# A change to a kernel

A Trainium2 kernel in Tile. Each change is traced through the code before it is run; then its result is given, and at the end why.

## The inputs

From the reference program:

~~~python
D_MODEL = 1024
BATCH = 1
SEQ = 512
DEPTH = 2
HEAD_DIM = 64
ROPE_THETA = 10000.0
RMS_EPS = 1e-6
NEG_INF = -1e30
FORCE_SCORE = 1e9
BAND_BLK = 128
DIL_GROUPS = ((128, 1), (512, 4), (2048, 16))
A_GROUPS = len(DIL_GROUPS)
A_HEADS = 4
A_WIDTH = A_GROUPS * A_HEADS * HEAD_DIM
A_OUT = A_HEADS * HEAD_DIM
NSA_HEADS = 8
NSA_KV = 2
NSA_REP = NSA_HEADS // NSA_KV
NSA_Q_WIDTH = NSA_HEADS * HEAD_DIM
NSA_KV_WIDTH = NSA_KV * HEAD_DIM
NSA_BRANCHES = 3
CMP_LEN = 32
CMP_STRIDE = 16
CMP_HID = 256
SEL_LEN = 64
SEL_TOPK = 16
SEL_QBLK = 64
WIN_LEN = 512
D_FF = 2816
CONV_W = 3
N_MOD = 6
IN_SIZES = (A_WIDTH, A_WIDTH, A_WIDTH, NSA_Q_WIDTH,
            NSA_KV_WIDTH, NSA_KV_WIDTH, NSA_KV_WIDTH, NSA_KV_WIDTH, NSA_KV_WIDTH, NSA_KV_WIDTH,
            NSA_HEADS * NSA_BRANCHES, D_MODEL, D_MODEL)
N_IN = sum(IN_SIZES)
kernel_name = 'hybrid_dilated_nsa_convffn_adaln_block'
_drawn_inputs = setup_inputs
def setup_inputs(seed: int = 0) -> dict:
    key = jax.random.key(seed)
    ks = jax.random.split(key, 24)
    f32 = jnp.float32
    D = D_MODEL
    def nrm(k, shape, std):
        return jax.random.normal(k, shape, f32) * std
    return {
        'x': nrm(ks[0], (BATCH, SEQ, D), 1.0),
        'c': nrm(ks[1], (BATCH, D), 1.0),
        'norm1_g': 1.0 + nrm(ks[2], (DEPTH, D), 0.02),
        'norm2_g': 1.0 + nrm(ks[3], (DEPTH, D), 0.02),
        'final_g': 1.0 + nrm(ks[4], (D,), 0.02),
        'w_mod': nrm(ks[5], (DEPTH, D, N_MOD * D), 0.5 * D ** -0.5),
        'b_mod': nrm(ks[6], (DEPTH, N_MOD * D), 0.01),
        'w_in': nrm(ks[7], (DEPTH, D, N_IN), D ** -0.5),
        'cmp_pe_k': nrm(ks[8], (DEPTH, CMP_LEN, HEAD_DIM), 0.1),
        'cmp_pe_v': nrm(ks[9], (DEPTH, CMP_LEN, HEAD_DIM), 0.1),
        'cmp_w1_k': nrm(ks[10], (DEPTH, CMP_LEN * HEAD_DIM, CMP_HID), (CMP_LEN * HEAD_DIM) ** -0.5),
        'cmp_w2_k': nrm(ks[11], (DEPTH, CMP_HID, HEAD_DIM), CMP_HID ** -0.5),
        'cmp_w1_v': nrm(ks[12], (DEPTH, CMP_LEN * HEAD_DIM, CMP_HID), (CMP_LEN * HEAD_DIM) ** -0.5),
        'cmp_w2_v': nrm(ks[13], (DEPTH, CMP_HID, HEAD_DIM), CMP_HID ** -0.5),
        'w_br_a': nrm(ks[14], (DEPTH, A_OUT, D), A_OUT ** -0.5),
        'w_br_b': nrm(ks[15], (DEPTH, NSA_Q_WIDTH, D), NSA_Q_WIDTH ** -0.5),
        'w_out': nrm(ks[16], (DEPTH, D, D), D ** -0.5),
        'w_up': nrm(ks[17], (DEPTH, D, 2 * D_FF), D ** -0.5),
        'conv_w': nrm(ks[18], (DEPTH, CONV_W, 2 * D_FF), 0.5),
        'conv_b': nrm(ks[19], (DEPTH, 2 * D_FF), 0.01),
        'w_down': nrm(ks[20], (DEPTH, D_FF, D), D_FF ** -0.5),
    }
def setup_inputs(seed=0):
    import zlib
    import numpy as np
    out = dict(_drawn_inputs(seed))
    spreads = {}
    factors = {'norm1_g': 8.0,
     'norm2_g': 8.0,
     'final_g': 2.875,
     'b_mod': 6.003,
     'cmp_pe_k': 8.0,
     'cmp_pe_v': 7.875,
     'cmp_w1_k': 4.229,
     'cmp_w2_k': 4.299,
     'conv_b': 8.0}
    for name, (base, spread) in spreads.items():
        noise = np.random.default_rng([zlib.crc32(name.encode()), seed]).standard_normal(out[name].shape)
        drawn = base * np.exp(spread * noise) if base else spread * noise
        out[name] = jnp.asarray(drawn.astype(out[name].dtype))
    for name, factor in factors.items():
        out[name] = (out[name] * factor).astype(out[name].dtype)
    return out
~~~

## The kernel

This version passes the check below. Parts that the changes do not touch are left out, as marked.

~~~python
from contextlib import ExitStack, contextmanager
import numpy as np
import concourse.bass as bass
import concourse.tile as tile
from concourse import mybir
from concourse._compat import with_exitstack
F32 = mybir.dt.float32
F32R = mybir.dt.float32r
AF = mybir.ActivationFunctionType
ALU = mybir.AluOpType
AX = mybir.AxisListType
P = 128
S = 512
D = 1024
NB = S // P
KD = D // P
DEPTH = 2
HD = 64
DFF = 2816
NF = DFF // P
NU = 2 * NF
NCMP = 31
NEG = -1e30
EPS = 1e-6
C_TRI = 0
C_G0 = C_TRI + 512
C_G2 = C_G0 + 256
C_CM = C_G2 + P
C_VAL = C_CM + 4 * 32
C_COSN = C_VAL + 4
C_SINN = C_COSN + 256
C_COSP = C_SINN + 256
C_SINP = C_COSP + 256
C_END = C_SINP + 256
def shape_constants():
    t = np.zeros((P, C_END), np.float32)
    q = np.arange(P)[:, None]
    k = np.arange(P)[None, :]
    tri = np.where(k <= q, 0.0, NEG)
    t[:, C_TRI + 384:C_TRI + 512] = tri
    t[:, C_G0:C_G0 + P] = np.where(k >= q, 0.0, NEG)
    t[:, C_G0 + P:C_G0 + 2 * P] = tri
    t[:, C_G2:C_G2 + P] = np.where((k <= q) & ((q - k) % 4 == 0), 0.0, NEG)
    n = np.arange(32)
    for b in range(NB):
        tok = b * P + np.arange(P)
        ok = (16 * n[None, :] + 31 <= tok[:, None]) & (n[None, :] < NCMP)
        t[:, C_CM + 32 * b:C_CM + 32 * b + 32] = np.where(ok, 0.0, NEG)
        t[:, C_VAL + b] = ok.any(1)
    inv = (np.float32(1.0) / (np.float32(10000.0) ** (np.arange(0, HD, 2, dtype=np.float32) / np.float32(HD)))).astype(np.float32)
    ang = np.arange(S, dtype=np.float32)[:, None] * inv[None, :]
    cos, sin = np.cos(ang).astype(np.float32), np.sin(ang).astype(np.float32)
    cos2 = np.concatenate([cos, cos], 1)
    sin2 = np.concatenate([-sin, sin], 1)
    for src, nat, per in ((cos2, C_COSN, C_COSP), (sin2, C_SINN, C_SINP)):
        t[:, nat:nat + 256] = src.reshape(NB, P, HD).transpose(1, 0, 2).reshape(P, 256)
        t[:, per:per + 256] = src.reshape(P, NB, HD).reshape(P, 256)
    idn = np.concatenate([np.eye(P), np.ones((P, P))], 1).astype(np.float32)
    return {"consts": t, "idn": idn}
def together(*gens):
    gens = list(gens)
    while gens:
        for g in list(gens):
            if next(g, gens) is gens:
                gens.remove(g)
class Trunk:
    KEEP = dict(st=3, wh=2, wl=2, h=16, tmp=3)
    SLOTS = {
        "Y": dict(o=8, dq=12),
        "AT": dict(a=18, v=4, p=8, pt=4, dk=6, cst=1, kch=1, kcl=1, z32=1, sig=1, sall=2, sw=2, sz=1, stN=1, stP=1,
                   s16=4, hid=1, hidT=1, zv=1, w2=1, vc=1, den=8, nm=8),
        "ME": dict(yy=22, m=16, gate=2),
        "FF": dict(act=44, gate=2, wr=16),
        "ST": dict(macc=4, ms=16),
    }
    WIDE = ("wr", "ms", "macc")
    PBUFS = dict(mm=4, at=4)
    def __init__(self, ctx, tc, io, dbg=None):
        self.tc, self.nc, self.io, self.dbg = tc, tc.nc, io, dbg or {}
        self.keep = ctx.enter_context(tc.tile_pool(name="keep", bufs=1, side="right"))
        self.ps = ctx.enter_context(tc.tile_pool(name="ps", bufs=1, space=bass.MemoryType.PSUM))
        self.dr = ctx.enter_context(tc.tile_pool(name="dr", bufs=1, space=bass.MemoryType.DRAM))
        self.tags = {}
        self.n = 0
    @contextmanager
    def scope(self, name):
        with self.tc.tile_pool(name=name, bufs=1, side="left", reuse_waits="tile") as pool:
            old = dict(self.tags)
            for tag, n in self.SLOTS[name].items():
                self.tags[tag] = (pool, n // 2 if tag in self.WIDE else n)
            yield
            self.tags = old
    def t(self, tag, shape, dt=F32, bufs=None):
        self.n += 1
        pool, n = self.tags.get(tag, (self.keep, bufs or self.KEEP.get(tag)))
        return pool.tile(shape, dt, tag=tag, name=f"{tag}_{self.n}", bufs=n)
    def pt(self, tag, shape=None):
        self.n += 1
        return self.ps.tile(shape or [P, 512], F32, tag=tag, name=f"p{tag}_{self.n}", bufs=self.PBUFS[tag])
    def dump(self, name, ap):
        if name in self.dbg:
            self.nc.sync.dma_start(self.dbg[name], ap)
    def load_x(self, b, half):
        self.x[b, half] = self.t("h", [P, 512])
        self.nc.sync.dma_start(self.x[b, half], self.xd[b * P:(b + 1) * P, half * 512:half * 512 + 512])
    def setup(self):
        nc, io = self.nc, self.io
# ... lines 108 to 119 left out
        for b in range(NB):
            for half in range(2):
                self.load_x(b, half)
        p0 = self.pt("at")
        nc.tensor.transpose(p0[:, 0:KD], crow, self.ident[0:KD, 0:KD])
        cc = self.t("cc", [P, KD], bufs=1)
# ... lines 126 to 129 left out
        nc.vector.scalar_tensor_tensor(th, th, 1.0, cc, op0=ALU.add, op1=ALU.mult)
        nc.vector.tensor_scalar(self.sc, th, 0.5, None, op0=ALU.mult)
        self.nhalf = self.t("nhalf", [P, 1], bufs=1)
        nc.vector.memset(self.nhalf, -0.5)
        p1 = self.pt("at")
        nc.tensor.transpose(p1[:, 0:P], rows[:, 0, :], self.ident)
        vc = self.t("veccol", [P, P], bufs=1)
        nc.vector.tensor_copy(vc, p1[:, 0:P])
        self.bmc = lambda l, g, k, n: vc[:, l * 48 + g * KD + k:l * 48 + g * KD + k + n]
        self.ngc = lambda l, which, k, n: vc[:, 96 + 16 * which + 8 * l + k:96 + 16 * which + 8 * l + k + n]
    def setup_late(self):
        nc, io = self.nc, self.io
        rows = self.t("st", [P, 5, P])
        off = {}
        for i, name in enumerate(("cmp_pe_k", "cmp_pe_v")):
            o = off[name] = 32 * i
            nc.sync.dma_start(rows[o:o + 32, 0, :], io[name].rearrange("l (a b) d -> (l a) (b d)", b=2))
            half = io[name].rearrange("l (a b) d -> (l a) b d", b=2)
            nc.sync.dma_start(rows[o:o + 32, 1, 0:64], half[:, 1, :])
            nc.sync.dma_start(rows[o:o + 32, 1, 64:128], half[:, 0, :])
        cw = io["conv_w"].rearrange("l w (k p) -> (l w k) p", p=P)
        cb = io["conv_b"].rearrange("l (k p) -> (l k) p", p=P)
# ... lines 152 to 155 left out
        cols = self.t("cols", [P, 128 + 352], bufs=1)
        p1 = self.pt("at")
        nc.tensor.transpose(p1[:, 0:64], rows[0:64, 0, :], self.ident[0:64, 0:64])
        nc.tensor.transpose(p1[:, 64:128], rows[0:64, 1, :], self.ident[0:64, 0:64])
        p2 = self.pt("at")
        nc.tensor.transpose(p2[:, 0:128], rows[:, 2, :], self.ident)
        nc.tensor.transpose(p2[:, 128:256], rows[:, 3, :], self.ident)
        nc.tensor.transpose(p2[:, 256:352], rows[0:96, 4, :], self.ident[0:96, 0:96])
        nc.vector.tensor_copy(cols[:, 0:128], p1[:, 0:128])
        nc.vector.tensor_copy(cols[:, 128:480], p2[:, 0:352])
        self.pec = lambda s, l: cols[:, off["cmp_pe_" + s] + 16 * l:off["cmp_pe_" + s] + 16 * l + 16]
        self.pesw = lambda s, l: cols[:, 64 + off["cmp_pe_" + s] + 16 * l:64 + off["cmp_pe_" + s] + 16 * l + 16]
        self.cwc = lambda l, w, k: cols[:, 128 + (l * 3 + w) * NU + k:128 + (l * 3 + w) * NU + k + 1]
        self.cbc = lambda l, k: cols[:, 128 + 264 + l * NU + k:128 + 264 + l * NU + k + 1]
    def mod_part(self, l, g, c0, n, tags):
        nc, io = self.nc, self.io
        acc = self.t(tags[0], [P, n])
        nk = min(KD, 1024 // n) if tags[1] in self.WIDE else 1
        for k0 in range(0, KD, nk):
            w = self.t(tags[1], [P, nk, n])
            nc.sync.dma_start(w, io["w_mod"][l, k0 * P:(k0 + nk) * P, g * D + c0:g * D + c0 + n].rearrange("(k p) c -> p k c", p=P))
            for k in range(k0, k0 + nk):
                if k == 0:
                    nc.vector.tensor_scalar(acc, w[:, 0], self.sc[:, 0:1], None, op0=ALU.mult)
                else:
                    nc.vector.scalar_tensor_tensor(acc, w[:, k - k0], self.sc[:, k:k + 1], acc, op0=ALU.mult, op1=ALU.add)
        p = self.pt("at")
        for j in range(n // P):
            nc.tensor.matmul(p[:, j:j + 1], acc[:, j * P:(j + 1) * P], self.ones[:, 0:1], start=True, stop=True)
        return p[:, 0:n // P], self.bmc(l, g, c0 // P, n // P)
    def mod_affine(self, l, which, AB, c0, n, tags):
        nc = self.nc
        A, B = AB
        s = slice(c0 // P, (c0 + n) // P)
        p, b = self.mod_part(l, 3 * which + 1, c0, n, tags)
        nc.vector.tensor_tensor(A[:, s], p, b, op=ALU.add)
        nc.vector.scalar_tensor_tensor(A[:, s], A[:, s], 1.0, self.ngc(l, which, c0 // P, n // P), op0=ALU.add, op1=ALU.mult)
        p, b = self.mod_part(l, 3 * which, c0, n, tags)
        nc.vector.tensor_tensor(B[:, s], p, b, op=ALU.add)
    def new_AB(self):
        return self.t("modA", [P, KD], bufs=3), self.t("modB", [P, KD], bufs=3)
    def mod_gate(self, l, which, n, tags):
        nc = self.nc
        row = self.dr.tile([D], F32, tag="gd", name=f"gd{l}{which}", bufs=2)
        gc = self.t("gcol", [P, KD], bufs=2)
        for c0 in range(0, D, n):
            p, b = self.mod_part(l, 3 * which + 2, c0, n, tags)
            nc.vector.tensor_tensor(gc[:, c0 // P:(c0 + n) // P], p, b, op=ALU.add)
        nc.sync.dma_start(row.rearrange("(k p) -> p k", p=P), gc)
        return row
    def row_bc(self, row):
        out = []
        for half in range(2):
            g = self.t("gate", [P, 512])
            self.nc.sync.dma_start(g, row[half * 512:half * 512 + 512].partition_broadcast(P))
            out.append(g)
        return out
    def rstd(self, b):
        nc = self.nc
        ss = self.t("ss", [P, 2], bufs=4)
        for half in range(2):
            junk = self.t("tmp", [P, 512])
            nc.scalar.activation(junk, self.x[b, half], AF.Square, accum_out=ss[:, half:half + 1])
        nc.vector.tensor_tensor(ss[:, 0:1], ss[:, 0:1], ss[:, 1:2], op=ALU.add)
        nc.vector.tensor_scalar(ss[:, 0:1], ss[:, 0:1], 1.0 / D, EPS, op0=ALU.mult, op1=ALU.add)
        r = self.t("rs", [P, 1], bufs=4)
        nc.gpsimd.tensor_tensor(r, ss[:, 0:1], self.nhalf, op=ALU.pow)
        return r
    def norm_rows(self, blocks, tag):
        out = []
        for b in blocks:
            r = self.rstd(b)
            xn = []
            for half in range(2):
                t = self.t(tag, [P, 512])
                self.nc.vector.tensor_scalar(t, self.x[b, half], r, None, op0=ALU.mult)
                xn.append(t)
            out.append(xn)
        return out
    def norm_chunk(self, xn, k, b0, AB, HL):
        nc = self.nc
        n = len(xn) * P
        c = slice(b0 * P, b0 * P + n)
        p = self.pt("at")[:, 0:n]
        for b in range(len(xn)):
            nc.tensor.transpose(p[:, b * P:(b + 1) * P], xn[b][k // 4][:, (k % 4) * P:(k % 4 + 1) * P], self.ident)
        hh, hl = HL[0][k], HL[1][k]
        A, B = AB[0][:, k:k + 1], AB[1][:, k:k + 1]
        f = self.t("tmp", [P, S])[:, 0:n]
        nc.scalar.activation(hh[:, c], p, AF.Identity, scale=A, bias=B)
        nc.vector.tensor_scalar(f, p, A, B, op0=ALU.mult, op1=ALU.add)
        (nc.gpsimd if k % 2 else nc.vector).tensor_tensor(hl[:, c], f, hh[:, c].bitcast(F32), op=ALU.subtract)
    def new_H(self):
        H = ([], [])
        for k in range(KD):
            for x in H:
                x.append(self.t("h", [P, S], F32R))
        return H
    def norm(self, AB, tag):
        xn = self.norm_rows((0, 1), tag)
        H = self.new_H()
        for k in range(6):
            self.norm_chunk(xn, k, 0, AB, H)
        xm = self.norm_rows((2, 3), tag)
        for k in (6, 7):
            self.norm_chunk(xn, k, 0, AB, H)
        for k in range(KD):
            self.norm_chunk(xm, k, 2, AB, H)
        return H
    def split(self, st, shape, tags=("wh", "wl")):
        hi = self.t(tags[0], shape, F32R)
        lo = self.t(tags[1], shape, F32R)
        self.nc.scalar.activation(hi, st, AF.Copy)
        self.nc.vector.tensor_sub(lo, st, hi.bitcast(F32))
        return hi, lo
    def w_tok(self, src, k0, nk, segs, N, tags=("wh", "wl")):
        st = self.t("st", [P, nk, N])
        off = 0
        for c0, c1 in segs:
            self.nc.sync.dma_start(st[:, :, off:off + c1 - c0],
                                   src[k0 * P:(k0 + nk) * P, c0:c1].rearrange("(k p) c -> p k c", p=P))
            off += c1 - c0
        return self.split(st, [P, nk, N], tags)
    def mm3(self, out, sh, sl, mh, ml, first, last):
        nc = self.nc
        nc.tensor.matmul(out, sh, mh, start=first, stop=False)
        nc.tensor.matmul(out, sh, ml, start=False, stop=False)
        nc.tensor.matmul(out, sl, mh, start=False, stop=last)
    def proj_steps(self, src, segs, H, evac, perm=False, tags="mm", resident=0, rtag=None):
        N = sum(b - a for a, b in segs)
        ps = [self.pt(tags) for _ in range(NB)]
        nk = len(H[0])
        def mm(b, k, w, e):
            s = slice(b, S, 4) if perm else slice(b * P, (b + 1) * P)
            self.mm3(ps[b][:, :N], H[0][k][:, s], H[1][k][:, s], w[0][:, e, :], w[1][:, e, :], k == 0, k == nk - 1)
        for k0 in range(0, nk - resident, 2):
            w = self.w_tok(src, k0, 2, segs, N)
            for k in (k0, k0 + 1):
                for b in range(NB):
                    mm(b, k, w, k - k0)
            yield
        if resident:
            r = 2 if rtag in self.WIDE else 1
            ws = [self.w_tok(src, k0, r, segs, N, (rtag, rtag)) for k0 in range(nk - resident, nk, r)]
            for bs in ((0, 1), (2, 3)):
                for k in range(nk - resident, nk):
                    for b in bs:
                        mm(b, k, ws[(k - nk + resident) // r], k % r)
                for b in bs:
                    evac(b, ps[b])
        else:
            for b in range(NB):
                evac(b, ps[b])
        yield
    def proj_tok(self, *args, **kw):
        for _ in self.proj_steps(*args, **kw):
            pass
    def proj_feat(self, src, c0, H, out):
        wh, wl = self.w_tok(src, 0, KD, [(c0, c0 + P)], P)
        for k in range(KD):
            self.mm3f(out, wh[:, k], wl[:, k], H[0][k], H[1][k], k == 0, k == KD - 1)
    def proj_feat_halves(self, src, cols, H, tags):
        ws = [self.w_tok(src, 0, KD, [(c0, c0 + P)], P, tags) for c0 in cols]
        ps = [self.pt("mm") for _ in cols]
        for half in range(2):
            s = slice(half * 256, half * 256 + 256)
            for (wh, wl), p in zip(ws, ps):
                for k in range(KD):
                    self.mm3f(p[:, s], wh[:, k], wl[:, k], H[0][k][:, s], H[1][k][:, s], k == 0, k == KD - 1)
        return ps
    def mm3f(self, out, wh, wl, hh, hl, first, last):
        nc = self.nc
        nc.tensor.matmul(out, wh, hh, start=first, stop=False)
        nc.tensor.matmul(out, wh, hl, start=False, stop=False)
        nc.tensor.matmul(out, wl, hh, start=False, stop=last)
    def rope_terms(self, a, m, src, cosc, sinc, b, nh):
        nc = self.nc
        co = self.cst[:, cosc + b * HD:cosc + (b + 1) * HD]
        si = self.cst[:, sinc + b * HD:sinc + (b + 1) * HD]
        s4 = src.rearrange("p (h u f) -> p h u f", u=2, f=32)
        si4 = si.rearrange("p (u f) -> p u f", u=2)[:, None, :, :].to_broadcast([P, nh, 2, 32])
        nc.vector.tensor_tensor(m.rearrange("p (h u f) -> p h u f", u=2, f=32), s4[:, :, ::-1, :], si4, op=ALU.mult)
        co3 = co[:, None, :].to_broadcast([P, nh, HD])
        nc.vector.tensor_tensor(a.rearrange("p (h f) -> p h f", f=HD), src.rearrange("p (h f) -> p h f", f=HD), co3, op=ALU.mult)
    def qs_pair(self, blocks, tag):
        nc = self.nc
        p = self.pt("at")
        for b in range(NB):
            nc.tensor.transpose(p[:, b * P:(b + 1) * P], blocks[b], self.ident)
        out = []
        for h in range(2):
# ... lines 347 to 349 left out
            nc.vector.tensor_sub(o[z, :], p[a, :], o[a, :].bitcast(F32))
            out.append(o)
        return out
    def k_dup(self, blocks, tag):
        nc = self.nc
        p = self.pt("at")
        for b in range(NB):
            nc.tensor.transpose(p[:, b * P:(b + 1) * P], blocks[b].rearrange("p u d -> p (u d)"), self.ident)
        kh = self.t(tag, [P, S], F32R)
        kl = self.t(tag, [P, S], F32R)
        nc.scalar.activation(kh, p, AF.Copy)
        nc.vector.tensor_sub(kl, p, kh.bitcast(F32))
        return kh, kl
    def softmax_rows(self, ps, mask, pout, negm, den):
        nc = self.nc
        nc.vector.tensor_tensor_reduce(out=pout, in0=ps, in1=mask, scale=-0.125, scalar=3e38, op0=ALU.add, op1=ALU.min,
                                       accum_out=negm)
        nc.scalar.activation(pout, pout, AF.Exp, bias=negm, scale=-1.0, accum_out=den)
    def hilo(self, src, hi, lo, scale=1.0):
        nc = self.nc
        nc.scalar.activation(hi, src, AF.Copy, scale=scale)
        if scale == 1.0:
            nc.vector.tensor_sub(lo, src, hi.bitcast(F32))
        else:
            nc.vector.scalar_tensor_tensor(lo, src, scale, hi.bitcast(F32), op0=ALU.mult, op1=ALU.subtract)
    def dil_proj(self, l, H, g):
        nc, W = self.nc, self.io["w_in"][l]
        qk = [self.t("dq", [P, 512]) for b in range(NB)]
        kd = [self.t("dq", [P, 4, 2, HD]) for b in range(NB)]
        def ev(b, p):
            nc.scalar.activation(qk[b], p, AF.Copy)
            tmp = self.t("tmp", [P, 512])
            self.rope_terms(qk[b], tmp, qk[b], C_COSP if g else C_COSN, C_SINP if g else C_SINN, b, 8)
            x, m = (z[:, 256:].rearrange("p (h f) -> p h f", f=HD)[:, :, None, :].to_broadcast([P, 4, 2, HD]) for z in (qk[b], tmp))
            nc.gpsimd.tensor_tensor(kd[b], x, m, op=ALU.add)
            nc.vector.tensor_add(qk[b][:, 0:256], qk[b][:, 0:256], tmp[:, 0:256])
        return qk, kd, self.proj_steps(W, [(256 * g, 256 * g + 256), (768 + 256 * g, 1024 + 256 * g)], H, ev, perm=g > 0)
    def dil_heads(self, g, qk, kd, V, out):
        nc, cst = self.nc, self.cst
        st = self.stN if g == 0 else self.stP[:, :, g - 1, :]
# ... lines 390 to 469 left out
    def values0(self, l, H):
        nc = self.nc
        V0 = [v[:, e] for v in (self.t("v", [P, 2, 256]) for _ in range(2)) for e in range(2)]
        sig = self.t("sig", [P, NB, 24], bufs=1)
        def ev(b, p):
            nc.scalar.activation(sig[:, b, :], p[:, 256:280], AF.Tanh, scale=0.5)
            nc.scalar.activation(V0[b], p[:, 0:256], AF.Copy)
        yield V0
        yield from self.proj_steps(self.io["w_in"][l], [(1536, 1792), (3584, 3608)], H, ev)
        nc.vector.tensor_scalar(sig, sig, 1.0, 0.5, op0=ALU.add, op1=ALU.mult)
        self.sg = sig.rearrange("p b (h r) -> p b h r", r=3)
    def values12(self, l, H):
        V12 = [self.t("v", [P, 512]) for b in range(NB)]
        yield [v[:, 0:256] for v in V12], [v[:, 256:512] for v in V12]
        yield from self.proj_steps(self.io["w_in"][l], [(1792, 2304)], H,
                                   lambda b, p: self.nc.scalar.activation(V12[b], p, AF.Copy), perm=True)
    def dil_combine(self, l, O):
        nc = self.nc
        sd = self.dr.tile([S, 24], F32, tag="sd", name=f"sd{l}", bufs=1)
        nc.sync.dma_start(sd[:, 0:8].rearrange("(i p) c -> p i c", p=P), self.stN)
        nc.sync.dma_start(sd[:, 8:24].rearrange("(p b) c -> p b c", b=NB), self.stP.rearrange("p b g c -> p b (g c)"))
        Wt = []
        for view in (sd.rearrange("(i p) c -> p i c", p=P), sd.rearrange("(p b) c -> p b c", b=NB)):
            st = self.t("sall", [P, NB, 24], bufs=2)
            nc.sync.dma_start(st, view)
            sv = st.rearrange("p b (g s h) -> p b g s h", g=3, s=2)
            mn = self.t("s16", [P, NB, 4], bufs=4)
            nc.vector.tensor_tensor(mn, sv[:, :, 0, 0, :], sv[:, :, 1, 0, :], op=ALU.min)
            nc.vector.tensor_tensor(mn, mn, sv[:, :, 2, 0, :], op=ALU.min)
            e = self.t("sw", [P, NB, 3, 4], bufs=2)
            nc.vector.tensor_tensor(e, mn[:, :, None, :].to_broadcast([P, NB, 3, 4]), sv[:, :, :, 0, :], op=ALU.subtract)
            nc.scalar.activation(e, e, AF.Exp)
            z = self.t("sz", [P, NB, 3, 4], bufs=1)
            nc.vector.tensor_tensor(z, e, sv[:, :, :, 1, :], op=ALU.mult)
            zs = self.t("s16", [P, NB, 4], bufs=4)
            nc.vector.tensor_tensor(zs, z[:, :, 0, :], z[:, :, 1, :], op=ALU.add)
            nc.vector.tensor_tensor(zs, zs, z[:, :, 2, :], op=ALU.add)
            nc.vector.reciprocal(zs, zs)
            nc.vector.tensor_tensor(e, e, zs[:, :, None, :].to_broadcast([P, NB, 3, 4]), op=ALU.mult)
            Wt.append(e)
        y = [self.t("o", [P, S]) for c in range(2)]
        for hp in range(2):
            for g in range(3):
                w = Wt[min(g, 1)][:, :, g, 2 * hp:2 * hp + 2, None].to_broadcast([P, NB, 2, HD])
                nc.vector.tensor_tensor(O[g][hp], O[g][hp], w, op=ALU.mult)
            nc.vector.tensor_add(O[1][hp], O[1][hp], O[2][hp])
            pn, pp = self.pt("at"), self.pt("at", [P, NB, P])
            for b in range(NB):
                nc.tensor.transpose(pn[:, b * P:(b + 1) * P], O[0][hp][:, b].rearrange("p u d -> p (u d)"), self.ident)
                nc.tensor.transpose(pp[:, b], O[1][hp][:, b].rearrange("p u d -> p (u d)"), self.ident)
            yn = self.t("tmp", [P, 512])
            nc.scalar.activation(yn, pn, AF.Copy)
            nc.vector.tensor_tensor(y[hp].rearrange("p (i b) -> p b i", b=NB), pp, yn.rearrange("p (i b) -> p b i", b=NB), op=ALU.add)
        return y
    def cmp_blocks(self, l, H):
        nc = self.nc
        T2 = {}
        ps = self.proj_feat_halves(self.io["w_in"][l], (2816, 2944), H, ("wh", "wl"))
        for which, p in zip("kv", ps):
            t2 = [self.t("dq", [P, 8, 62]) for _ in range(2)]
            for g in range(2):
                for par in range(2):
                    v = p[g * 64:g * 64 + 64, :].rearrange("p (m e) -> p m e", e=16)
                    pe = (self.pec if g == par else self.pesw)(which, l)[g * 64:g * 64 + 64]
                    for c in range(2):
                        nc.vector.tensor_tensor(t2[c][par * 64:par * 64 + 64, :, g * 31:g * 31 + 31],
                                                v[:, c:31 + c, par::2].rearrange("p n a -> p a n"),
                                                pe[:, 8 * c:8 * c + 8, None].to_broadcast([64, 8, 31]), op=ALU.add)
            T2[which] = t2
        return T2
    def compress(self, l, T2, KC):
        nc, io = self.nc, self.io
        for which in "kv":
            t2 = T2[which]
            ph = self.pt("at")
            for j in range(8):
                w1 = self.t("a", [P, 2, 256])
                nc.sync.dma_start(w1, io["cmp_w1_" + which][l, j * 256:(j + 1) * 256, :].rearrange("(k p) c -> p k c", p=P))
                for a in range(2):
                    nc.tensor.matmul(ph[0:62, 0:256], t2[j // 4][:, 2 * (j % 4) + a, :], w1[:, a, :],
                                     start=j + a == 0, stop=j + a == 8)
                if j % 4 == 3:
                    yield
            hid = self.t("hid", [62, 256], bufs=1)
            nc.scalar.activation(hid, ph[0:62, 0:256], AF.Tanh, scale=0.5)
            nc.vector.scalar_tensor_tensor(hid, hid, 1.0, ph[0:62, 0:256], op0=ALU.add, op1=ALU.mult)
            pt = self.pt("at")
            for c in range(2):
                nc.tensor.transpose(pt[:, c * 64:c * 64 + 62], hid[:, c * P:(c + 1) * P], self.ident[0:62, 0:62])
            hT = self.t("hidT", [P, 2, 62], bufs=1)
            nc.vector.tensor_scalar(hT, pt[:, 0:128].rearrange("p (c n) -> p c n", c=2)[:, :, 0:62], 0.5, None, op0=ALU.mult)
            w2 = self.t("w2", [P, 2, 2, HD], bufs=1)
            for c in range(2):
                nc.sync.dma_start(w2[:, :, c, :], io["cmp_w2_" + which][l].rearrange("(k p) c -> p k c", p=P))
            po = self.pt("at")
            if which == "k":
                for c in range(2):
                    nc.tensor.matmul(po[:, 0:62], w2[:, c].rearrange("p u d -> p (u d)"), hT[:, c], start=c == 0, stop=c == 1)
                kch = self.t("kch", [P, 2, 32], F32R, bufs=1)
                kcl = self.t("kcl", [P, 2, 32], F32R, bufs=1)
                z = self.t("z32", [P, 2, 32], bufs=1)
                nc.vector.memset(z, 0.0)
                nc.vector.tensor_copy(z[:, :, 0:31], po[:, 0:62].rearrange("p (g n) -> p g n", g=2))
                self.hilo(z, kch, kcl)
                KC["k"] = (kch, kcl)
            else:
                for g in range(2):
                    for c in range(2):
                        nc.tensor.matmul(po[0:31, g * HD:(g + 1) * HD], hT[:, c, g * 31:(g + 1) * 31], w2[:, c, 0], start=c == 0, stop=c == 1)
                vc = self.t("vc", [32, 2, P], F32R, bufs=1)
                z = self.t("zv", [32, 2, HD], bufs=1)
                nc.vector.memset(z, 0.0)
                nc.vector.tensor_copy(z[0:31], po[0:31, 0:128].rearrange("p (g d) -> p g d", g=2))
                self.hilo(z, vc[:, :, 0:HD], vc[:, :, HD:P])
                KC["v"] = vc
            yield
    def nsa_keys(self, l, H, V, kd):
        nc = self.nc
        for b in range(NB):
            V.append(self.t("a", [P, 2, 2, P], F32R))
        for g in range(2):
            for bb in range(2):
                kd[g, bb] = self.t("dq", [P, 2, 2, 2, HD])
        def ev(b, p):
            kk = self.t("tmp", [P, 256])
            v = p.rearrange("p (r s c) -> p r s c", r=2, s=2)
            nc.scalar.activation(kk.rearrange("p (r c) -> p r c", r=2), v[:, :, 0, :], AF.Copy)
            vv = v[:, :, 1, :].rearrange("p r (g d) -> p r g d", g=2)
            nc.scalar.activation(V[b][:, :, :, 0:HD], vv, AF.Copy)
            nc.vector.tensor_sub(V[b][:, :, :, HD:P], vv, V[b][:, :, :, 0:HD].bitcast(F32))
            tmp = self.t("tmp", [P, 512])[:, 0:256]
            self.rope_terms(kk, tmp, kk, C_COSN, C_SINN, b, 4)
            for g in range(2):
                x, m = (z.rearrange("p (r g d) -> p r g d", r=2, g=2)[:, :, g, None, :].to_broadcast([P, 2, 2, HD]) for z in (kk, tmp))
                nc.gpsimd.tensor_tensor(kd[g, b // 2][:, b % 2], x, m, op=ALU.add)
        yield from self.proj_steps(self.io["w_in"][l], [(3072, 3584)], H, ev)
    def nsa_queries(self, l, H, KC, qr, PC):
        nc, cst, sg = self.nc, self.cst, self.sg
        qn = [self.t("dq", [P, 512]) for b in range(NB)]
        for g in range(2):
            for bb in range(2):
                qr[g, bb] = self.t("dq", [P, 2, 256])
        def ev(b, p):
            nc.scalar.activation(qn[b], p, AF.Copy)
            t, m = self.t("tmp", [P, 512]), self.t("tmp", [P, 512])
            self.rope_terms(t, m, qn[b], C_COSN, C_SINN, b, 8)
            for g in range(2):
                c = slice(g * 256, g * 256 + 256)
                nc.vector.tensor_tensor(qr[g, b // 2][:, b % 2], t[:, c], m[:, c], op=ALU.add)
        yield from self.proj_steps(self.io["w_in"][l], [(2304, 2816)], H, ev)
        for g in range(2):
            p = self.pt("at", [P, NB, 4, 32])
            for hp in range(2):
                qs = self.qs_pair([qn[b][:, (2 * g + hp) * P:(2 * g + hp + 1) * P] for b in range(NB)], "dk")
                for u in range(2):
                    for b in range(NB):
                        o = p[:, b, 2 * hp + u, :]
                        nc.tensor.matmul(o, qs[u][:, b * P:(b + 1) * P], KC["k"][0][:, g], start=True, stop=False)
                        nc.tensor.matmul(o, qs[u][:, b * P:(b + 1) * P], KC["k"][1][:, g], start=False, stop=True)
            pc = self.t("a", [P, NB, 4, 32])
            cm = cst[:, C_CM:C_CM + 128].rearrange("p (b n) -> p b n", b=4)[:, :, None, :].to_broadcast([P, NB, 4, 32])
            nc.vector.tensor_tensor(pc, p, cm, op=ALU.add)
            mx = self.t("s16", [P, NB, 4])
            nc.vector.tensor_reduce(mx, pc, op=ALU.max, axis=AX.X)
            nc.vector.tensor_tensor(pc, pc, mx[:, :, :, None].to_broadcast([P, NB, 4, 32]), op=ALU.subtract)
            nc.scalar.activation(pc, pc, AF.Exp, scale=0.125)
            den = self.t("s16", [P, NB, 4])
            nc.vector.tensor_reduce(den, pc, op=ALU.add, axis=AX.X)
            nc.vector.reciprocal(den, den)
            nc.vector.tensor_tensor(den, den, sg[:, :, 4 * g:4 * g + 4, 0], op=ALU.mult)
            nc.vector.tensor_tensor(den, den, cst[:, C_VAL:C_VAL + 4, None].to_broadcast([P, NB, 4]), op=ALU.mult)
            nc.vector.tensor_tensor(pc, pc, den[:, :, :, None].to_broadcast([P, NB, 4, 32]), op=ALU.mult)
            PC.append(pc)
            yield
    def nsa(self, KC, V, kd, qr, PC, y):
        nc, cst, sg = self.nc, self.cst, self.sg
        KT, QS, OP = {}, {}, {}
        def prep(g):
            for r in range(2):
                KT[g, r] = self.k_dup([kd[g, b // 2][:, b % 2, r] for b in range(NB)], "a")
            QS[g] = []
            for hp in range(2):
                QS[g] += self.qs_pair([qr[g, b // 2][:, b % 2, hp * P:(hp + 1) * P] for b in range(NB)], "a")
            for c in range(2):
                y.append(self.t("o", [P, S]))
        def probs(g, i, r, out):
            n = P * (i + 1)
# ... lines 657 to 659 left out
            for h in range(4):
                p = self.pt("at")
                q = QS[g][h][:, i * P:(i + 1) * P]
                nc.tensor.matmul(p[:, :n], q, kh[:, :n], start=True, stop=False)
                nc.tensor.matmul(p[:, :n], q, kl[:, :n], start=False, stop=True)
                pp = self.t("p", [P, 512])
                nm = self.t("nm", [P, 1])
                self.softmax_rows(p[:, :n], tri, pp[:, :n], nm, den[:, h:h + 1])
                out.append(pp)
                yield
            w = self.t("den", [P, 4])
            nc.vector.reciprocal(w, den)
            nc.vector.tensor_tensor(w, w, sg[:, i, 4 * g:4 * g + 4, 1 + r], op=ALU.mult)
            for h in range(4):
                nc.vector.tensor_scalar(out[h][:, :n], out[h][:, :n], w[:, h:h + 1], None, op0=ALU.mult)
        def pv(o, src, v, rows, first, last):
            p = self.pt("at")
            for h in range(4):
                nc.tensor.transpose(p[rows, h * P:(h + 1) * P], src(h), self.ident)
            th, tl = self.t("pt", [P, 512], F32R), self.t("pt", [P, 512], F32R)
            self.hilo(p[rows], th[rows], tl[rows])
            nc.tensor.matmul(o, v, th[rows], start=first, stop=False)
            nc.tensor.matmul(o, v, tl[rows], start=False, stop=last)
        def values(g, i, r, Ps):
            if r == 0:
                OP[g, i] = self.pt("at")
            o = OP[g, i]
            for j in range(i + 1):
                pv(o, lambda h: Ps[h][:, j * P:(j + 1) * P], V[j][:, r, g, :], slice(0, P), r + j == 0, False)
                yield
            if r == 0:
                return
            pv(o, lambda h: PC[g][:, i, h, :], KC["v"][:, g, :], slice(0, 32), False, True)
            ol = self.t("tmp", [P, 512])
            nc.scalar.activation(ol[0:64, :], o[64:128, :], AF.Copy)
            o4 = o.rearrange("p (c u q) -> p c u q", c=2, u=2)
            l4 = ol.rearrange("p (c u q) -> p c u q", c=2, u=2)
            for c in range(2):
                for u in range(2):
                    nc.vector.tensor_tensor(y[2 * g + c][u * 64:u * 64 + 64, i * P:(i + 1) * P], o4[0:64, c, u, :],
                                            l4[0:64, c, u, :], op=ALU.add)
            yield
        before = iter(())
        for g in range(2):
            prep(g)
            for i in range(NB):
                for r in range(2):
                    Ps = []
                    together(probs(g, i, r, Ps), before)
                    before = values(g, i, r, Ps)
                    yield
        together(before)
        yield
    def gates(self, l, H, G):
        W = self.io["w_in"][l]
        for m in range(KD):
            for c0 in (3608, 4632):
                pg = self.pt("mm")
                self.proj_feat(W, c0 + m * P, H, pg)
                sg = self.t("dq", [P, S])
                self.nc.scalar.activation(sg, pg, AF.Tanh, scale=0.5)
                G.append(sg)
                yield
    def merge(self, l, G, yA, yB):
        nc, io = self.nc, self.io
        M = ([], [])
        Y = []
        for ys in (yA, yB):
            hl = ([], [])
            for y in ys:
                hi, lo = self.t("yy", [P, S], F32R), self.t("yy", [P, S], F32R)
                self.hilo(y, hi, lo)
                hl[0].append(hi)
                hl[1].append(lo)
            Y.append(hl)
        for m2 in range(4):
            wa = self.w_tok(io["w_br_a"][l], 0, 2, [(m2 * 256, m2 * 256 + 256)], 256)
            wb = self.w_tok(io["w_br_b"][l], 0, 4, [(m2 * 256, m2 * 256 + 256)], 256)
            for m in (2 * m2, 2 * m2 + 1):
                cs = slice((m % 2) * P, (m % 2 + 1) * P)
                parts = []
                for x, w in ((0, wa), (1, wb)):
                    py = self.pt("at")
                    nk = len(Y[x][0])
                    for k in range(nk):
                        self.mm3f(py, w[0][:, k, cs], w[1][:, k, cs], Y[x][0][k], Y[x][1][k], k == 0, k == nk - 1)
                    sg = G[2 * m + x]
                    nc.vector.scalar_tensor_tensor(sg, sg, 1.0, py, op0=ALU.add, op1=ALU.mult)
                    parts.append(sg)
                nc.vector.tensor_add(parts[0], parts[0], parts[1])
                hi, lo = self.t("m", [P, S], F32R), self.t("m", [P, S], F32R)
                self.hilo(parts[0], hi, lo, 0.5)
                M[0].append(hi)
                M[1].append(lo)
        return M
    def residual(self, src, Hs, gate, rtag, spill=True):
        nc = self.nc
        new = self.dr.tile([S, D], F32, tag="xd", name=f"xd_{self.n}", bufs=2) if spill else None
        for b in range(NB):
            for half in range(2):
                self.load_x(b, half)
        gate = self.row_bc(gate)
        for half in range(2):
            cs = slice(half * 512, half * 512 + 512)
            def ev(b, p):
                t = self.t("tmp", [P, 512])
                nc.vector.tensor_tensor(t, p, gate[half], op=ALU.mult)
                x = self.x[b, half]
                nc.vector.tensor_add(x, x, t)
                if spill:
                    nc.sync.dma_start(new[b * P:(b + 1) * P, cs], x)
            self.proj_tok(src, [(half * 512, half * 512 + 512)], Hs, ev, tags=("mm", "at")[half], resident=8 * half, rtag=rtag)
        self.xd = new
    def ffn(self, l, H):
        nc, io = self.nc, self.io
        act = ([], [])
        W = io["w_up"][l]
        early = {}
        cols = (0, NF, 1, NF + 1)
        for c, p in zip(cols, self.proj_feat_halves(W, [c * P for c in cols], H, ("wr", "wr"))):
            early[c] = p
        for j in range(NF):
            u2 = self.t("wr", [P, 2, S])
            for e, col in enumerate((j, NF + j)):
                p = early.get(col)
                if p is None:
                    p = self.pt("mm")
                    self.proj_feat(W, col * P, H, p)
                u = u2[:, e]
                nc.scalar.activation(u, p, AF.Identity, scale=self.cwc(l, 2, col), bias=self.cbc(l, col))
                nc.vector.scalar_tensor_tensor(u[:, 1:], p[:, :S - 1], self.cwc(l, 1, col), u[:, 1:], op0=ALU.mult, op1=ALU.add)
                nc.vector.scalar_tensor_tensor(u[:, 2:], p[:, :S - 2], self.cwc(l, 0, col), u[:, 2:], op0=ALU.mult, op1=ALU.add)
            ug, uv = u2[:, 0], u2[:, 1]
            t = self.t("tmp", [P, 512])
            nc.scalar.activation(t, ug, AF.Tanh, scale=0.5)
            nc.vector.scalar_tensor_tensor(t, t, 1.0, ug, op0=ALU.add, op1=ALU.mult)
            nc.vector.tensor_tensor(uv, uv, t, op=ALU.mult)
            hi, lo = self.t("act", [P, S], F32R), self.t("act", [P, S], F32R)
            self.hilo(uv, hi, lo, 0.5)
            act[0].append(hi)
            act[1].append(lo)
        return act
    def run(self):
        nc, io = self.nc, self.io
        self.setup()
        AB = self.new_AB()
        for l in range(DEPTH):
            with self.scope("Y"):
                if l == 0:
                    with self.scope("ST"):
                        xn = self.norm_rows(range(NB), "dq")
                        H = self.new_H()
                        d0 = None
                        for kp in range(4):
                            self.mod_affine(0, 0, AB, kp * 256, 256, ("macc", "ms"))
                            for k in (2 * kp, 2 * kp + 1):
                                self.norm_chunk(xn, k, 0, AB, H)
                            if kp == 0:
                                self.setup_late()
                            d0 = d0 or self.dil_proj(l, H, 0)
                            next(d0[2])
                        T2 = None
                else:
                    H = self.norm(AB, "dq")
                    T2 = self.cmp_blocks(l, H)
                    d0 = self.dil_proj(l, H, 0)
                with self.scope("AT"):
                    self.cst = self.t("cst", [P, C_END])
                    nc.sync.dma_start(self.cst, io["consts"])
                    self.stN, self.stP = self.t("stN", [P, NB, 8]), self.t("stP", [P, NB, 2, 8])
                    low = ("a", "a")
                    together(d0[2])
                    v0 = self.values0(l, H)
                    V0 = next(v0)
                    T2 = T2 or self.cmp_blocks(l, H)
                    together(v0)
                    gate1 = self.mod_gate(l, 0, 512, low)
                    d1 = self.dil_proj(l, H, 1)
                    O0, O1, O2, KC, VN, kd, qr, PC, G, yB = [], [], [], {}, [], {}, {}, [], [], []
                    together(self.dil_heads(0, *d0[:2], V0, O0), d1[2])
                    v12 = self.values12(l, H)
                    V1, V2 = next(v12)
                    together(v12, self.compress(l, T2, KC))
                    AB = self.new_AB()
                    for c0 in (0, 512):
                        self.mod_affine(l, 1, AB, c0, 512, low)
                    d2 = self.dil_proj(l, H, 2)
                    together(self.dil_heads(1, *d1[:2], V1, O1), d2[2])
                    together(self.dil_heads(2, *d2[:2], V2, O2), self.nsa_keys(l, H, VN, kd))
                    together(self.nsa_queries(l, H, KC, qr, PC))
                    yA = self.dil_combine(l, (O0, O1, O2))
                    together(self.nsa(KC, VN, kd, qr, PC, yB), self.gates(l, H, G))
                with self.scope("ME"):
                    M = self.merge(l, G, yA, yB)
                    self.residual(io["w_out"][l], M, gate1, "yy")
            if l == 0 and "x1" in self.dbg:
                for b in range(NB):
                    for hf in range(2):
                        nc.sync.dma_start(self.dbg["x1"][b * P:(b + 1) * P, hf * 512:hf * 512 + 512], self.x[b, hf])
            with self.scope("FF"):
                H = self.norm(AB, "act")
                act = self.ffn(l, H)
                gate2 = self.mod_gate(l, 1, 1024, ("wr", "wr"))
                if l + 1 < DEPTH:
                    AB = self.new_AB()
                    self.mod_affine(l + 1, 0, AB, 0, 1024, ("wr", "wr"))
                self.residual(io["w_down"][l], act, gate2, "wr", l + 1 < DEPTH)
                if l + 1 == DEPTH:
                    fg = self.row_bc(io["final_g"])
                    for b in range(NB):
                        r = self.rstd(b)
                        for half in range(2):
                            o = self.t("act", [P, 512])
                            nc.vector.scalar_tensor_tensor(o, self.x[b, half], r, fg[half], op0=ALU.mult, op1=ALU.mult)
                            nc.sync.dma_start(io["out"][0, b * P:(b + 1) * P, half * 512:half * 512 + 512], o)
@with_exitstack
def trunk_kernel(ctx: ExitStack, tc: tile.TileContext, io, dbg=None):
    Trunk(ctx, tc, io, dbg).run()
_INS = ["x", "c", "norm1_g", "norm2_g", "final_g", "w_mod", "b_mod", "w_in", "cmp_pe_k", "cmp_pe_v",
        "cmp_w1_k", "cmp_w2_k", "cmp_w1_v", "cmp_w2_v", "w_br_a", "w_br_b", "w_out", "w_up",
        "conv_w", "conv_b", "w_down"]
def kernel(**inputs):
    import concourse.bacc as _bacc
    from concourse.bass_utils import run_bass_kernel_spmd as _run
    nc = _bacc.Bacc("TRN2", target_bir_lowering=False, num_devices=1)
    arrays, io = {}, {}
    for name in _INS:
        a = np.ascontiguousarray(inputs[name])
        arrays[f"in_{name}_dram"] = a
        io[name] = nc.dram_tensor(f"in_{name}_dram", a.shape, mybir.dt.from_np(a.dtype), kind="ExternalInput").ap()
    for name, a in shape_constants().items():
        arrays[f"{name}_dram"] = a
        io[name] = nc.dram_tensor(f"{name}_dram", a.shape, F32, kind="ExternalInput").ap()
    io["out"] = nc.dram_tensor("out_0_dram", (1, S, D), F32, kind="ExternalOutput").ap()
    with tile.TileContext(nc) as tc:
        trunk_kernel(tc, io)
    r = _run(nc, [arrays], core_ids=[0])
    return r.results[0]["out_0_dram"]
~~~

## The check

Each version is built for the chip and then run in the instruction-level simulator with its race detector on. The run must end, and the outputs must be finite and agree with the reference within bounds. A version can fail by a data race, a semaphore race, a deadlock, NaN or inf, wrong values, a read of memory that it has not written, or a refusal by the build. The simulator fills memory that was never written with NaN and refuses most reads of bytes that still belong to an earlier tile. Tile gives a tile its slot at its first write; tiles of one tag take their slots in the order in which the code first writes them, while other ready work may be reordered; a deadlock over slots is found when the kernel is built. The race detector takes semaphore waits and drains, with what follows from them, as order. Queue order serves between TensorE's matmuls and transposes, except in the row-tile case below; on another engine it does not order a compute instruction's write after an earlier compute instruction's read, whatever the distance. It also counts as data races, when nothing orders them, two engines on one PSUM bank and 32-partition quadrant, reads included; two matmuls from different row tiles of one tiling mode into one bank and quadrant; and two Pool instructions in which different Q7 cores both read or both write the same 16 partitions, the cores being counted from each operand's start partition. A wait on an engine's compute instruction covers its earlier compute instructions. Most reads of SBUF or PSUM bytes last written under another tensor's name are refused, padding included.

## Change 1, to the kernel above

~~~diff
--- before.py
+++ after.py
@@ -1,4 +1,5 @@
 from contextlib import ExitStack, contextmanager
+from itertools import chain
 import numpy as np
 import concourse.bass as bass
 import concourse.tile as tile
@@ -57,6 +58,11 @@
         t[:, per:per + 256] = src.reshape(P, NB, HD).reshape(P, 256)
     idn = np.concatenate([np.eye(P), np.ones((P, P))], 1).astype(np.float32)
     return {"consts": t, "idn": idn}
+def part(gen, n):
+    for i in range(n):
+        next(gen, None)
+        if i % 2:
+            yield
 def together(*gens):
     gens = list(gens)
     while gens:
@@ -179,6 +185,7 @@
                     nc.vector.tensor_scalar(acc, w[:, 0], self.sc[:, 0:1], None, op0=ALU.mult)
                 else:
                     nc.vector.scalar_tensor_tensor(acc, w[:, k - k0], self.sc[:, k:k + 1], acc, op0=ALU.mult, op1=ALU.add)
+            yield
         p = self.pt("at")
         for j in range(n // P):
             nc.tensor.matmul(p[:, j:j + 1], acc[:, j * P:(j + 1) * P], self.ones[:, 0:1], start=True, stop=True)
@@ -187,22 +194,23 @@
         nc = self.nc
         A, B = AB
         s = slice(c0 // P, (c0 + n) // P)
-        p, b = self.mod_part(l, 3 * which + 1, c0, n, tags)
+        p, b = yield from self.mod_part(l, 3 * which + 1, c0, n, tags)
         nc.vector.tensor_tensor(A[:, s], p, b, op=ALU.add)
         nc.vector.scalar_tensor_tensor(A[:, s], A[:, s], 1.0, self.ngc(l, which, c0 // P, n // P), op0=ALU.add, op1=ALU.mult)
-        p, b = self.mod_part(l, 3 * which, c0, n, tags)
+        p, b = yield from self.mod_part(l, 3 * which, c0, n, tags)
         nc.vector.tensor_tensor(B[:, s], p, b, op=ALU.add)
     def new_AB(self):
         return self.t("modA", [P, KD], bufs=3), self.t("modB", [P, KD], bufs=3)
-    def mod_gate(self, l, which, n, tags):
-        nc = self.nc
-        row = self.dr.tile([D], F32, tag="gd", name=f"gd{l}{which}", bufs=2)
+    def gate_row(self):
+        self.n += 1
+        return self.dr.tile([D], F32, tag="gd", name=f"gd{self.n}", bufs=2)
+    def mod_gate(self, l, which, row, n, tags):
+        nc = self.nc
         gc = self.t("gcol", [P, KD], bufs=2)
         for c0 in range(0, D, n):
-            p, b = self.mod_part(l, 3 * which + 2, c0, n, tags)
+            p, b = yield from self.mod_part(l, 3 * which + 2, c0, n, tags)
             nc.vector.tensor_tensor(gc[:, c0 // P:(c0 + n) // P], p, b, op=ALU.add)
         nc.sync.dma_start(row.rearrange("(k p) -> p k", p=P), gc)
-        return row
     def row_bc(self, row):
         out = []
         for half in range(2):
@@ -752,23 +760,26 @@
                 M[0].append(hi)
                 M[1].append(lo)
         return M
-    def residual(self, src, Hs, gate, rtag, spill=True):
+    def residual(self, src, Hs, row, rtag, spill=True):
         nc = self.nc
         new = self.dr.tile([S, D], F32, tag="xd", name=f"xd_{self.n}", bufs=2) if spill else None
         for b in range(NB):
             for half in range(2):
                 self.load_x(b, half)
-        gate = self.row_bc(gate)
+        gate = []
         for half in range(2):
             cs = slice(half * 512, half * 512 + 512)
             def ev(b, p):
+                if not gate:
+                    gate.extend(self.row_bc(row))
                 t = self.t("tmp", [P, 512])
                 nc.vector.tensor_tensor(t, p, gate[half], op=ALU.mult)
                 x = self.x[b, half]
                 nc.vector.tensor_add(x, x, t)
                 if spill:
                     nc.sync.dma_start(new[b * P:(b + 1) * P, cs], x)
-            self.proj_tok(src, [(half * 512, half * 512 + 512)], Hs, ev, tags=("mm", "at")[half], resident=8 * half, rtag=rtag)
+            yield from self.proj_steps(src, [(half * 512, half * 512 + 512)], Hs, ev, tags=("mm", "at")[half],
+                                       resident=8 * half, rtag=rtag)
         self.xd = new
     def ffn(self, l, H):
         nc, io = self.nc, self.io
@@ -811,7 +822,7 @@
                         H = self.new_H()
                         d0 = None
                         for kp in range(4):
-                            self.mod_affine(0, 0, AB, kp * 256, 256, ("macc", "ms"))
+                            together(self.mod_affine(0, 0, AB, kp * 256, 256, ("macc", "ms")))
                             for k in (2 * kp, 2 * kp + 1):
                                 self.norm_chunk(xn, k, 0, AB, H)
                             if kp == 0:
@@ -833,25 +844,25 @@
                     V0 = next(v0)
                     T2 = T2 or self.cmp_blocks(l, H)
                     together(v0)
-                    gate1 = self.mod_gate(l, 0, 512, low)
+                    gate1, ABn = self.gate_row(), self.new_AB()
+                    mods = chain(self.mod_gate(l, 0, gate1, 512, low), *(self.mod_affine(l, 1, ABn, c0, 512, low) for c0 in (0, 512)))
                     d1 = self.dil_proj(l, H, 1)
                     O0, O1, O2, KC, VN, kd, qr, PC, G, yB = [], [], [], {}, [], {}, {}, [], [], []
-                    together(self.dil_heads(0, *d0[:2], V0, O0), d1[2])
+                    together(self.dil_heads(0, *d0[:2], V0, O0), d1[2], part(mods, 16))
                     v12 = self.values12(l, H)
                     V1, V2 = next(v12)
-                    together(v12, self.compress(l, T2, KC))
-                    AB = self.new_AB()
-                    for c0 in (0, 512):
-                        self.mod_affine(l, 1, AB, c0, 512, low)
+                    together(v12, self.compress(l, T2, KC), part(mods, 16))
+                    AB = ABn
                     d2 = self.dil_proj(l, H, 2)
-                    together(self.dil_heads(1, *d1[:2], V1, O1), d2[2])
+                    together(self.dil_heads(1, *d1[:2], V1, O1), d2[2], part(mods, 16))
+                    together(mods)
                     together(self.dil_heads(2, *d2[:2], V2, O2), self.nsa_keys(l, H, VN, kd))
                     together(self.nsa_queries(l, H, KC, qr, PC))
                     yA = self.dil_combine(l, (O0, O1, O2))
                     together(self.nsa(KC, VN, kd, qr, PC, yB), self.gates(l, H, G))
                 with self.scope("ME"):
                     M = self.merge(l, G, yA, yB)
-                    self.residual(io["w_out"][l], M, gate1, "yy")
+                    together(self.residual(io["w_out"][l], M, gate1, "yy"))
             if l == 0 and "x1" in self.dbg:
                 for b in range(NB):
                     for hf in range(2):
@@ -859,11 +870,12 @@
             with self.scope("FF"):
                 H = self.norm(AB, "act")
                 act = self.ffn(l, H)
-                gate2 = self.mod_gate(l, 1, 1024, ("wr", "wr"))
+                gate2 = self.gate_row()
+                mods = [self.mod_gate(l, 1, gate2, 1024, ("wr", "wr"))]
                 if l + 1 < DEPTH:
                     AB = self.new_AB()
-                    self.mod_affine(l + 1, 0, AB, 0, 1024, ("wr", "wr"))
-                self.residual(io["w_down"][l], act, gate2, "wr", l + 1 < DEPTH)
+                    mods.append(self.mod_affine(l + 1, 0, AB, 0, 1024, ("wr", "wr")))
+                together(self.residual(io["w_down"][l], act, gate2, "wr", l + 1 < DEPTH), chain(*mods))
                 if l + 1 == DEPTH:
                     fg = self.row_bc(io["final_g"])
                     for b in range(NB):
~~~

### Trace

1. Hunks in order.
- `chain` import and `part(gen, n)`: advances `gen` n times, yields after every second advance.
- `mod_part` yields after each `k0` weight load; `mod_affine` and `mod_gate` become generators. Tags: "a", "wr", "macc"/"ms", PSUM "at".
- `gate_row` allocates the DRAM tile "gd" (bufs=2) apart from `mod_gate`.
- `residual` becomes a generator; `row_bc` moves into the first `ev` call. Tags "gate", "tmp", "h".
- `run`: the ST call is wrapped in `together`; the AT mods are interleaved with `dil_heads`, `values12`, `compress`; the FF mods are interleaved with `residual`.

2. ST scope: `together(self.mod_affine(...))` drains one generator, so the traced order equals the old one. ME scope: `together(self.residual(...))` likewise, apart from the later `row_bc`.

3. Yield count in AT. Tag "a" is not in `WIDE`, so `nk = 1` and each `mod_part` yields 8 times. `mod_gate` with n=512 has 2 parts (16 yields); two `mod_affine` calls have 2 parts each (32). Total 48 = 3 × 16. The tail of a part (matmuls, adds, the `gd` DMA) runs on the next advance: the `gate1` write is traced on advance 17, in the second `together`. The last tail runs in `together(mods)`. `gate1` is read in ME and `ABn` in FF, both later. This closes.

4. Does `gate2` get written before it is read in FF? `nk = min(8, 1024 // 1024) = 1`, so `mod_gate` yields 8 times and its 9th advance traces `nc.sync.dma_start(row.rearrange(...), gc)`. `residual` half 0 has `nk = len(H[0]) = 22`, `resident = 0`: 11 yields, and `evac` comes on advance 12. Round 9 precedes round 12, so the write is traced before `row_bc(row)`. For ME, `gate1` was written long before.

5. `ev` reads `cs` and `half` from the loop of its own generator, which is suspended inside `yield from`; the values are those of the current half. Two "gate" tiles fit gate=2; the final `fg` tiles wait on reads by `ev`, which do not depend on them.

6. FF, layer 0, rounds. The chain has 24 yields: gate acc in rounds 1–8; round 9 holds the gate tail and allocates the A acc (rounds 9–16); round 17 holds the A tail and allocates the B acc (rounds 17–24); round 25 holds the B tail. `residual` goes first in each round: rounds 1–11 half 0 weights, round 12 half 0 `evac`. Half 1 has `resident = 8`: `range(0, 14, 2)` gives 7 trips, rounds 13–19; round 20 traces the resident loads, their matmuls and all `evac`. Round 21 ends it.

7. Slots of "wr": it is in `WIDE`, so 16 // 2 = 8 slots. In round 20, `r = 2` and `ws` covers `range(14, 22, 2)`: 4 calls of `w_tok(..., (rtag, rtag))`, each making a hi and a lo tile. That is 8 "wr" tiles.

8. Must all 8 be held at once? The loop is `for bs in ((0, 1), (2, 3))` outside `for k in range(14, 22)`. `ws[0]` is read for blocks 0,1 first and again for blocks 2,3 after `ws[3]` has been read for blocks 0,1. The k order within a block is fixed by accumulation into `ps[b]`. If TensorE keeps the traced order, `ws[0]` is released only after `ws[3]` is in use, and the resident set needs all 8 slots. The B acc, a "wr" tile first written in round 17 by `tensor_scalar(acc, w[:, 0], ...)`, is held until the matmuls of round 25, so 7 slots remain.

9. Can the B acc finish early and free its slot? It needs w tiles k=0..7, all tag "wr". Rounds 17, 18, 19 trace k=0,1,2. Round 20 traces the 8 resident tiles, then k=3. Tiles of one tag are first written in code order, so w(k=3) gets a slot only after all 8 resident tiles have theirs. The acc cannot be released before the 8th resident tile (`ws[3]` lo) is written.

10. Can reordering of ready work release `ws[0]` early? The matmuls `mm(2, 14, ...)`, `mm(3, 14, ...)` write `ps[2]`, `ps[3]`, separate "at" tiles, and need only `ws[0]`, `act` and the earlier k of those blocks. With 7 slots, `ws[0..2]` and `ws[3]` hi are written. The matmuls for blocks 0,1 at k=20 need `ws[3]` lo in the third matmul of `mm3` and stall. Blocks 2,3 at k=14,15 are then ready work; run ahead, they release `ws[0]` and give `ws[3]` lo a slot. So step 8 holds only under traced order, and the "wr" shortage alone does not prove a cycle.

11. PSUM tag "at", 4 slots. Half 1 uses `tags="at"`: `ps = [self.pt(tags) for _ in range(NB)]` is first written in round 13 (`mm(b, 0)` for b=0..3) and takes all 4 slots until `evac` in round 20. The A tail in round 17 does `p = self.pt("at")` and matmuls from the A acc. This fifth "at" tile waits for a slot until `evac(0, ps[0])` has read `ps[0]`. So the A acc, a "wr" tile, is also held until then.

12. Consequence for "wr": at round 20 both the A acc (waits for the "at" slot) and the B acc (step 9) are held, leaving 6 slots for the 8 resident tiles. `ws[0..2]` take 6. With run-ahead, all four blocks run k=14,15 and release `ws[0]`; `ws[3]` takes those 2 slots; k=20,21 complete; `evac` frees "at"; the A tail runs; w(k=3) gets a slot. The w tiles k=0..2 of B are read by VectorE into the B acc without waiting on the A tail, so they are released. Under free reordering by readiness a schedule exists.

13. Do the resident tiles depend on anything blocked? `w_tok` stages in "st" (3 slots): DMA into st(ws[3]) waits for st(ws[0]) to be split, which is possible. `evac` needs "tmp" and "gate" tiles, whose order involves no mod tile. `act` tiles are only read. Round 9 "at" tile is freed before round 13 by its add into `gc`. The A tail's adds into `A` are stalled VectorE work that later ready work must pass. No hard cycle remains once reordering is granted.

14. Layer 1 FF: only the gate part, finished in round 9; all 8 slots are free at round 20.

15. AT interleave. One "a" acc is now held across each `together`, out of 18 slots. In the second `together`, `compress` holds `ph` ("at") over its yields while the gate tail takes one more "at" tile: 2 of 4, with `v12` on "mm". `w1` tiles turn over. Advance 9 of each `part` takes an "at" tile inside `dil_heads`; at such a point one or two accs are live. The "a" and "at" use in `dil_heads` is in left-out lines and cannot be counted.

16. "modA"/"modB" have bufs=3: the AB of norm 1, `ABn`, then the next; `ABn` is first written no earlier than the second `together`. No shortage. No arithmetic changed, and no new operand placement appears.

17. Weighing. The riskiest place is layer 0 FF, rounds 17–20: the A-tail matmuls wait for an "at" slot held until round 20, and 8 resident tiles share 6 slots. Both are resolved by reordering of ready work, which the stated rule allows, since tag order (`ps` before `p`, `ws` before w(k=3)) is satisfiable per step 12. A slot deadlock remains possible in `dil_heads`, unseen. The moved read of `gate2` is closed by the round 9 write. The forecast is a pass, with deadlock the main alternative.

Verdict before the run: it passes the check (chance of passing: 62 in 100).

### Result

The version passed the check.

## Why change 1 passed

A near version produced NaN or inf:

~~~text
NonfiniteError: gd1538_7086 has 65536 nan elements, 100%
~~~

From that version to this one:

~~~diff
--- before.py
+++ after.py
@@ -761,5 +761,5 @@
                 M[1].append(lo)
         return M
-    def residual(self, src, Hs, gate, rtag, spill=True):
+    def residual(self, src, Hs, row, rtag, spill=True):
         nc = self.nc
         new = self.dr.tile([S, D], F32, tag="xd", name=f"xd_{self.n}", bufs=2) if spill else None
@@ -767,8 +767,10 @@
             for half in range(2):
                 self.load_x(b, half)
-        gate = self.row_bc(gate)
+        gate = []
         for half in range(2):
             cs = slice(half * 512, half * 512 + 512)
             def ev(b, p):
+                if not gate:
+                    gate.extend(self.row_bc(row))
                 t = self.t("tmp", [P, 512])
                 nc.vector.tensor_tensor(t, p, gate[half], op=ALU.mult)
~~~

The most fragile place is the read of `gate2` in the FF scope. `gate_row()` only allocates the DRAM tile. Its one write, `nc.sync.dma_start(row.rearrange("(k p) -> p k", p=P), gc)`, now sits at the end of a generator, and `together(self.residual(...), chain(*mods))` advances `residual` first. The deciding rule comes from the code's traced order: a read gets a dependency only on a write traced before it.

With `n = 1024`, `nk = 1`, so `mod_part` yields 8 times and the write is traced in round 9. Half 0 of `residual` has 22 k-chunks: 11 yields, first `ev` in round 12. The lines `if not gate: gate.extend(self.row_bc(row))` put the read there, after the write.

The near version called `self.row_bc(gate)` at the top of `residual`, in round 1, eight rounds before the write. Its message names a `gd` tile with 65536 NaN, 100%; 65536 = 128 × 512 is one broadcast half of unwritten memory. The tile is a `gate2` row, and layer 0 reads its row first; `gate1` is written in AT, before ME. The passing original had the same early `row_bc`, protected because `mod_gate` ran to its end before `residual` was called. The run was in the simulator only; a chip was not run.

The trace in hindsight. The forecast was right. Step 4 decided it: write in round 9, read in round 12. Step 15 is false in "advance 9 of each `part` takes an "at" tile inside `dil_heads`": the second `part` runs beside `v12` and `compress`; `dil_heads` accompanies the first and third, and the third also takes one on its first advance (33). Step 15 rested on left-out `dil_heads` lines. Step 10 is false in placing `ws[3]` lo in the third matmul of `mm3`: the lo weight tile is passed as `ml`, which the second matmul, `matmul(out, sh, ml, ...)`, reads; the stall at k=20 stands. Steps 10 to 13 rested on Tile moving ready work ahead (6 "wr" slots for 8 resident tiles, 4 "at" slots for 5 tiles); the build found no slot deadlock, which settles both doubts for this version, without showing which schedule was taken.

To carry over. When a producer becomes a generator interleaved with its consumer, count the round in which its final write is traced and the round of the first read of that tile; the read must be traced later.
